# A change to a kernel

A Trainium2 kernel in raw Bass. Each change is traced through the code before it is run; then its result is given, and at the end why.

## The inputs

From the reference program:

~~~python
D_MODEL = 1024
BATCH = 1
SEQ = 256
DEPTH = 1
DEC_BATCH = 1
DEC_SEQ = 64
PAST_LEN = 512
CHUNK = 64
Q_BLOCK = 128
FOX_HD = 64
FOX_HEADS = (D_MODEL // 2) // FOX_HD
FOX_W = FOX_HEADS * FOX_HD
DIFF_HD = 64
DIFF_HEADS = (D_MODEL // 2) // (2 * DIFF_HD)
DIFF_W = DIFF_HEADS * 2 * DIFF_HD
MIX_WIDTH = FOX_W + DIFF_W
OFF_FQ = 0
OFF_FK = OFF_FQ + FOX_W
OFF_FV = OFF_FK + FOX_W
OFF_FF = OFF_FV + FOX_W
OFF_DQ = OFF_FF + FOX_HEADS
OFF_DK = OFF_DQ + DIFF_W
OFF_DV = OFF_DK + DIFF_W
IN_COLS = OFF_DV + DIFF_W
NUM_BUCKETS = 32
MAX_DISTANCE = 128
N_EXPERTS = 32
TOP_K = 4
D_FF = D_MODEL
SWIGLU_LIMIT = 7.0
SWIGLU_ALPHA = 1.702
PLE_DIM = 256
NORM_EPS = 1e-6
SUBLN_EPS = 1e-5
NEG_INF = -1e30
FORGET_BIAS_INIT = 2.0
kernel_name = "fox_diff_hybrid_moe_stream_step"
_drawn_inputs = setup_inputs
def setup_inputs(seed: int = 0) -> dict:
    key = jax.random.key(seed)
    ks = iter(jax.random.split(key, 40))
    f32 = jnp.float32
    def nrm(shape, scale=1.0):
        return jax.random.normal(next(ks), shape, f32) * scale
    inp = {}
    inp["x_prompt"] = nrm((BATCH, SEQ, D_MODEL))
    inp["x_sample"] = nrm((DEC_BATCH, DEC_SEQ, D_MODEL))
    inp["p_prompt"] = nrm((DEPTH, BATCH, SEQ, PLE_DIM))
    inp["p_sample"] = nrm((DEPTH, DEC_BATCH, DEC_SEQ, PLE_DIM))
    inp["cache_fox_k"] = nrm((DEPTH, DEC_BATCH, PAST_LEN, FOX_HEADS, FOX_HD))
    inp["cache_fox_v"] = nrm((DEPTH, DEC_BATCH, PAST_LEN, FOX_HEADS, FOX_HD))
    inp["cache_fox_logf"] = jax.nn.log_sigmoid(FORGET_BIAS_INIT + nrm((DEPTH, DEC_BATCH, PAST_LEN, FOX_HEADS)))
    inp["cache_diff_k"] = nrm((DEPTH, DEC_BATCH, PAST_LEN, DIFF_HEADS, 2, DIFF_HD))
    inp["cache_diff_v"] = nrm((DEPTH, DEC_BATCH, PAST_LEN, DIFF_HEADS, 2 * DIFF_HD))
    inp["g_mix"] = 1.0 + nrm((DEPTH, D_MODEL), 0.02)
    inp["w_in"] = nrm((DEPTH, D_MODEL, IN_COLS), D_MODEL ** -0.5)
    inp["b_forget"] = FORGET_BIAS_INIT + nrm((DEPTH, FOX_HEADS), 0.1)
    inp["diff_lambda"] = nrm((DEPTH, 4, DIFF_HD), 0.1)
    inp["diff_subln_g"] = 1.0 + nrm((DEPTH, 2 * DIFF_HD), 0.02)
    inp["rel_bias_table"] = nrm((NUM_BUCKETS, DIFF_HEADS), 0.1)
    inp["w_o"] = nrm((DEPTH, MIX_WIDTH, D_MODEL), MIX_WIDTH ** -0.5)
    inp["g_ffn"] = 1.0 + nrm((DEPTH, D_MODEL), 0.02)
    inp["w_router"] = nrm((DEPTH, D_MODEL, N_EXPERTS), D_MODEL ** -0.5)
    inp["b_router"] = nrm((DEPTH, N_EXPERTS), 0.01)
    inp["w_gate"] = nrm((DEPTH, N_EXPERTS, D_MODEL, D_FF), D_MODEL ** -0.5)
    inp["b_gate"] = nrm((DEPTH, N_EXPERTS, D_FF), 0.01)
    inp["w_up"] = nrm((DEPTH, N_EXPERTS, D_MODEL, D_FF), D_MODEL ** -0.5)
    inp["b_up"] = nrm((DEPTH, N_EXPERTS, D_FF), 0.01)
    inp["w_down"] = nrm((DEPTH, N_EXPERTS, D_FF, D_MODEL), D_FF ** -0.5)
    inp["b_down"] = nrm((DEPTH, N_EXPERTS, D_MODEL), 0.01)
    inp["g_ple"] = 1.0 + nrm((DEPTH, D_MODEL), 0.02)
    inp["w_ple_gate"] = nrm((DEPTH, D_MODEL, D_MODEL), D_MODEL ** -0.5)
    inp["w_ple_proj"] = nrm((DEPTH, PLE_DIM, D_MODEL), PLE_DIM ** -0.5)
    inp["g_final"] = 1.0 + nrm((D_MODEL,), 0.02)
    return inp
def setup_inputs(seed=0):
    import zlib
    import numpy as np
    out = dict(_drawn_inputs(seed))
    spreads = {}
    factors = {'b_gate': 8.0, 'b_up': 8.0, 'b_down': 8.0, 'g_ple': 44.966, 'g_final': 7.454}
    for name, (base, spread) in spreads.items():
        noise = np.random.default_rng([zlib.crc32(name.encode()), seed]).standard_normal(out[name].shape)
        drawn = base * np.exp(spread * noise) if base else spread * noise
        out[name] = jnp.asarray(drawn.astype(out[name].dtype))
    for name, factor in factors.items():
        out[name] = (out[name] * factor).astype(out[name].dtype)
    return out
~~~

## The kernel

This version passes the check below. Parts that the changes do not touch are left out, as marked.

~~~python
from contextlib import ExitStack
import itertools
import math
import numpy as np
import concourse.bass as bass
from concourse import mybir
F32 = mybir.dt.float32
BF16 = mybir.dt.bfloat16
I32 = mybir.dt.int32
U32 = mybir.dt.uint32
ALU = mybir.AluOpType
ACT = mybir.ActivationFunctionType
AXX = mybir.AxisListType.X
P = 128
D = 1024
DC = D // P
SEQ, DEC, PAST = 256, 64, 512
NTOK = SEQ + DEC
ROWS = [128, 128, 64]
COL = [64, 192, 0]
NT = 3
FH, HD = 8, 64
DH = 4
GW = 512
CHUNK = 64
OFF_FF = 3 * GW
# ... lines 27 to 41 left out
RIDERS = tuple(d + k + 1 for k, d in enumerate(DOUBLES))
# ... lines 43 to 49 left out
SC = [(0, 128), (128, 384), (384, 960)]
# ... lines 51 to 67 left out
def build(nc, A, O):
    ctx = ExitStack()
    with ctx:
# ... lines 71 to 74 left out
        ps = ctx.enter_context(nc.psum_tensor("ps", [P, 8, 512], F32))
        psf = ps[:, :, :].rearrange("p b n -> p (b n)")
        ring = sb("ring", [P, RING, DC * 512])
        early = sb("early", [P, 2, DC * 512])
        X = sb("X", [P, NT, D])
        H = sb("H", [P, NT, D])
        hT = sb("hT", [P, DC, NTOK])
        area = sb("area", [P, 9216])
        def piece(slot):
            return ring[:, slot, :].rearrange("p (c n) -> p c n", c=DC)
# ... lines 85 to 96 left out
        S = ring[:, 1, 0:4 * SW].rearrange("p (b n) -> p b n", b=4)
# ... lines 98 to 106 left out
        tokT = cut(GW).rearrange("p (c n s) -> p c n s", c=QC, n=2)
        actT = cut(GW).rearrange("p (c n s) -> p c n s", c=QC, n=2)
        tok_rows, gate, sig, up, act, yrow = [cut(GW) for _ in range(6)]
# ... lines 110 to 134 left out
        tokT_2 = cut(GW).rearrange("p (c n s) -> p c n s", c=QC, n=2)
# ... lines 136 to 148 left out
        wff = sb("wff", [P, DC, FH])
        wr = sb("wr", [P, DC, NE])
        br = sb("br", [P, NE])
        bf = sb("bf", [P, FH])
        subg = sb("subg", [P, P])
# ... lines 154 to 157 left out
        tabT = sb("tabT", [DH, NB])
        ss = sb("ss", [P, 4, NT])
        half = sb("half", [P, 12])
        ssd = sb("ssd", [P, NT, DH])
# ... lines 162 to 164 left out
        cc = sb("cc", [P, DH, NT])
# ... lines 166 to 180 left out
        bvec = ring[0:DH, 2, 3072:3840]
        zvec = ring[0:DH, 1, 0:768]
# ... lines 183 to 185 left out
        wout = [piece(3), piece(4)]
        wple = early[:, :, :].rearrange("p b n -> p (b n)").rearrange("p (c n) -> p c n", c=DC)
# ... lines 188 to 194 left out
        yscr = nc.dram_tensor("expert_rows", [NTOK * TOPK * 2, GW], F32, kind="Internal").ap()
        cscr = nc.dram_tensor("running_logs", [FH, KEYS], F32, kind="Internal").ap()
        rvec = nc.dram_tensor("rel_vector", [DH, 768], F32, kind="Internal").ap()
        rscr = nc.dram_tensor("rel_by_distance", [DH, P, 769], F32, kind="Internal").ap()
# ... lines 199 to 208 left out
        hT_ps, hT_sb = sem("hT_ps"), sem("hT_sb")
# ... lines 210 to 213 left out
        kr_ps, kr_sb = sem("kr_ps"), sem("kr_sb")
        s_ps, s_sb, exp_ok, prob_ok = sem("s_ps"), sem("s_sb"), sem("exp_ok"), sem("prob_ok")
        pt_ps, pt_sb, o_ps, o_sb = sem("pt_ps"), sem("pt_sb"), sem("o_ps"), sem("o_sb")
        sub_ss, sub_rstd, mixed_ok = sem("sub_ss"), sem("sub_rstd"), sem("mixed_ok")
# ... lines 218 to 236 left out
        OFF = {(1, "q"): OFF_D, (1, "k"): OFF_D + GW, (1, "v"): OFF_D + 2 * GW, (0, "q"): 0, (0, "k"): GW, (0, "v"): 2 * GW}
# ... lines 238 to 249 left out
        CHUNKS = [i for i, (x, kind, m) in enumerate(PRODUCTS) if kind != "v"]
# ... lines 251 to 254 left out
        def chunk(k):
            o = (k % CHUNK_SLOTS) * DC * P
            return chunks[:, o:o + DC * P].rearrange("p (c n) -> p c n", c=DC)
# ... lines 258 to 265 left out
        UNITS = [(1, u // 2, u % 2) for u in range(8)] + [(0, h // 2, h % 2) for h in range(8)]
        OUTS = [(2 * i, 2 * i + 1) for i in range(DH)] + [(8 + h,) for h in range(FH)]
        OUT_OF = {u: i for i, us in enumerate(OUTS) for u in us}
        NU, NO = len(UNITS), len(OUTS)
        PAIRS = NU // 2
        def outs_of(p):
            return [i for i, us in enumerate(OUTS) if 0 <= p < PAIRS and us[0] // 2 == p]
# ... lines 273 to 287 left out
        def _(sp):
            sp.dma_start(X[:, 0:2, :], A["x_prompt"][0].rearrange("(t p) n -> p t n", p=P)).then_inc(x_in, 16)
            sp.dma_start(X[0:DEC, 2, :], A["x_sample"][0]).then_inc(x_in, 16)
            for x, n in enumerate(("cache_fox_k", "cache_diff_k")):
# ... lines 292 to 298 left out
            def load_values(x):
                sp.dma_start(wv, w_in[:, :, OFF[x, "v"]:OFF[x, "v"] + GW]).then_inc(wv_in, 16)
            for k in range(4):
                load_chunk(k)
            load_values(1)
            for k in range(4, CHUNK_SLOTS):
                load_chunk(k)
            for x, n in enumerate(("cache_fox_v", "cache_diff_v")):
                sp.dma_start(vcache[x], A[n].rearrange(RE[n], p=P)).then_inc(vc_in, 16)
            def load(e, s, into=None, done=None):
                src = wexp[s // 2][bass.ds(e, 1), s % 2].rearrange("a p c n -> (a p) c n") if not isinstance(e, int) else wexp[s // 2][e, s % 2]
                sp.dma_start((ring if into is None else into)[:, s, :].rearrange("p (c n) -> p c n", c=QC), src).then_inc((done or wst)[s], 16)
            def wait_used(i, s):
                sp.wait_ge(piece_used, lin(i, PPI, s + 1))
            def load_logs(h):
                if h >= 2:
                    sp.wait_ge(s_sb, 2 * DH + h - 1)
                sp.dma_start(logs[:, h % 2, :], cscr[h:h + 1, :].to_broadcast([P, KEYS])).then_inc(logs_in[h % 2], 16)
            sp.wait_ge(ct_sb, 1)
            sp.dma_start(cscr[:, :], CT).then_inc(logs_out, 16)
            sp.wait_ge(logs_out, 16)
            load_logs(0)
            load_logs(1)
            sp.wait_ge(u_ps, EARLY)
            load_values(0)
            for k in range(CHUNK_SLOTS, len(CHUNKS)):
                sp.wait_ge(u_ps, CHUNKS[k - CHUNK_SLOTS] + 1)
                load_chunk(k)
            for h in range(2, FH):
                load_logs(h)
# ... lines 329 to 335 stand in the diff
            sp.wait_ge(out_dma, OUT_PRE)
            load(0, 0)
            sp.wait_ge(mixed_ok, 1)
            sp.wait_ge(o_ps, NO)
            for s in (1, 2, 5):
                load(0, s)
            sp.wait_ge(wo_ps, 2 * NT)
            for s in (3, 4):
                load(0, s)
            for s in range(2):
                load(1, s, early, ahead)
            for s in range(2):
                wait_used(FIRST, s)
                load(2, s)
            for s in range(2, PPI):
                wait_used(FIRST, s)
                load(1, s)
            sp.wait_ge(items_ok, 1)
            def loaded(i):
                return sp.value_load(loadtab[0:1, bass.ds(lin(i, 1), 1)], min_val=0, max_val=NE - 1)
            def load_around(i, between=None):
                e = loaded(item(i, 1))
                for s in range(2, PPI):
                    if s == 4 and between is not None:
                        sp.dma_start(wple[:, between * 4:between * 4 + 4, :],
                                     w_gate_rows[:, between * 4:between * 4 + 4, :]).then_inc(tail_in[0], 16)
                    wait_used(i, s)
                    load(e, s)
                e = loaded(item(i, 2))
                for s in range(2):
# ... lines 366 to 398 left out
            sp.dma_start(O["y_prompt"][0].rearrange("(t p) n -> p t n", p=P), H[:, 0:2, :]).then_inc(y_out, 16)
            sp.wait_ge(rows_ok, 4 * NT)
            sp.dma_start(O["y_sample"][0], H[0:DEC, 2, :]).then_inc(y_out, 16)
            sp.wait_ge(y_out, 32)
        @block.gpsimd
        def _(pool):
# ... lines 405 to 425 left out
            def power(tile, width, scale, eps, src_sem, src_n, dst_sem):
                pool.wait_ge(src_sem, src_n)
                link(g.tensor_scalar(tile, tile, scale, eps, ALU.mult, ALU.add))
# ... lines 429 to 438 left out
            for b, lo, hi in ranges:
                lo, hi = lo - first, hi - first + 1
                last = g.tensor_scalar(bvec[:, lo:hi], zvec[:, lo:hi], tabT[:, b:b + 1], None, ALU.add)
# ... lines 442 to 444 left out
            g.dma_start(rscr.rearrange("h p n -> p h n")[:, :, 0:768], rvec.unsqueeze(0).to_broadcast([P, DH, 768])).then_inc(rel_rows, 16)
            pool.wait_ge(rel_rows, 16)
            skew = bass.AP(rscr.tensor, P - 1, [[768, P], [769 * P, DH], [1, BW]])
# ... lines 448 to 451 left out
            for t in range(NT):
                r = ROWS[t]
                power(ssd[0:r, t, :], DH, 1.0 / P, SUB_EPS, sub_ss, t + 1, sub_rstd)
# ... lines 455 to 458 left out
            pool.wait_ge(kr_sb, 16)
# ... lines 460 to 462 left out
            pool.wait_ge(o_sb, NO)
# ... lines 464 to 496 left out
        def _(act_e):
# ... lines 498 to 504 left out
            for i, nm in enumerate(("g_mix", "g_ffn", "g_ple")):
# ... lines 506 to 508 left out
            def squares(k, t):
                r = ROWS[t]
                s.activation(H[0:r, t, :], X[0:r, t, :], ACT.Square, accum_out=ss[0:r, k, t:t + 1]).then_inc(sumsq, 1)
            def evac_T(k, gi):
                for j, c in enumerate((4, 5, 6, 7, 0, 1, 2, 3)):
                    act_e.wait_ge(hT_ps, DC * k + j + 1)
                    s.activation(hT[:, c, :], ps[:, c, 0:NTOK], ACT.Copy, scale=gT[:, 8 * gi + c:8 * gi + c + 1]).then_inc(hT_sb, 1)
# ... lines 516 to 520 left out
            s.dma_start(subg[:, :], A["diff_subln_g"].to_broadcast([P, P])).then_inc(small_in, 16)
# ... lines 522 to 543 left out
                ins.then_inc(u_sb, 1)
            for i in range(BEFORE):
                evac_product(i)
            act_e.wait_ge(zabs, 2)
            s.activation(lam[:, 2:4], lam[:, 0:2], ACT.Exp).then_inc(lse, 1)
            def evac_PT(i):
                act_e.wait_ge(pt_ps, i + 1)
                if i >= 2:
                    act_e.wait_ge(o_ps, i - 1)
                s.activation(PTs[:, i % 2, 0:384], ps[:, 4, 0:384], ACT.Copy)
                s.activation(PTs[:, i % 2, 384:640], ps[:, 5, 0:256], ACT.Copy)
                s.activation(PTs[0:64, i % 2, 640:704], ps[0:64, 5, 256:320], ACT.Copy).then_inc(pt_sb, 1)
            def evac_O(i):
                act_e.wait_ge(o_ps, i + 1)
                w, c0 = (P, GW + i * P) if i < DH else (HD, (i - DH) * HD)
                for t in range(NT):
                    r = ROWS[t]
                    u = OUTS[i][0]
                    last = s.activation(H[0:r, t, c0:c0 + w], ps[0:r, out_bank(i), t * P:t * P + w], ACT.Copy,
                                        scale=ri[0:r, u, t:t + 1])
                last.then_inc(o_sb, 1)
            def exponents(u):
                act_e.wait_ge(s_sb, u + 1)
                for t in range(NT):
                    r = ROWS[t]
                    v = S[0:r, u % 4, SC[t][0]:SC[t][1]]
                    last = s.activation(v, v, ACT.Exp, bias=mx[0:r, u, t:t + 1], accum_out=rs[0:r, u, t:t + 1])
                last.then_inc(exp_ok, 1)
            for p in range(PAIRS + 1):
                fills = iter(range(FILLED[p], FILLED[p + 1]))
# ... lines 574 to 589 stand in the diff
                    evac_O(o)
                for i in fills:
                    evac_product(i)
            for j, c in enumerate((4, 5, 6, 7, 0, 1, 2, 3)):
                act_e.wait_ge(hT_ps, DC + j + 1)
                s.activation(hT[:, c, :], ps[:, c, 0:NTOK], ACT.Copy).then_inc(hT_sb, 1)
            for t in range(NT):
                act_e.wait_ge(x1_ok, 2 * (t + 1))
                squares(1, t)
            for t in range(NT):
                r = ROWS[t]
                act_e.wait_ge(top_ok, t + 1)
                s.activation(w4[0:r, t, :], top[0:r, t, 0:TOPK], ACT.Exp, bias=wsum[0:r, 0, t:t + 1],
                             accum_out=wsum[0:r, 1, t:t + 1]).then_inc(w_exp, 1)
            def token_rows(i):
                act_e.wait_ge(rows_ps, lin(i, 1, 1))
                s.activation(tok_rows, ps[:, ROWS_BANK, :], ACT.Copy).then_inc(rows_sb, 1)
            def gate_sigmoid(i):
                act_e.wait_ge(g_sb, lin(i, 1, 1))
                s.activation(sig, gate, ACT.Sigmoid, scale=ALPHA).then_inc(sig_ok, 1)
            def act_columns(i):
                act_e.wait_ge(actT_ps, lin(i, 1, 1))
                s.activation(actT.rearrange("p c n s -> p (c n s)"), ps[:, ACT_BANK, :], ACT.Copy).then_inc(actT_ok, 1)
            def down_rows(i):
                act_e.wait_ge(yrow_free, lin(i, 1, 1))
                s.activation(yrow, ps[:, Y_BANK, :], ACT.Copy).then_inc(y_sb, 1)
            def trip(i, ld=None):
                gate_sigmoid(i)
                token_rows(item(i, 1))
                act_columns(i)
# ... lines 620 to 654 left out
            def evac_tile(t):
                r = ROWS[t]
                act_e.wait_ge(hT_ps, 2 * DC + t + 1)
                for c in range(DC):
                    ins = s.activation(hT[:, c, COL[t]:COL[t] + r], ps[:, 4 + c // 4, (c % 4) * P:(c % 4) * P + r],
                                       ACT.Copy, scale=gT[:, 16 + c:17 + c])
                ins.then_inc(hT_sb, 1)
# ... lines 662 to 665 left out
            for t in range(NT):
                r = ROWS[t]
                for h in range(2):
                    act_e.wait_ge(gt_ps, 2 * t + h + 1)
                    src = ps[0:r, gate_bank(t) + h, :] if t < 2 else down(ps[:, gate_bank(t), :], h)
                    s.activation(tsig[0:r, h * GW:(h + 1) * GW], src, ACT.Sigmoid).then_inc(tg_ok, 1)
# ... lines 672 to 676 left out
        def _(pe):
            T = nc.tensor
            def mm(out, lhsT, rhs, first, last):
                return T.matmul(out, lhsT, rhs, start=first, stop=last)
# ... lines 681 to 683 left out
            def rows_to_T(k, order, guard):
                for c in order:
                    guard(c)
                    for t in range(NT):
                        r = ROWS[t]
                        last = T.transpose(ps[:, c, COL[t]:COL[t] + r], H[0:r, t, c * P:(c + 1) * P], ident[0:r, 0:r])
                    last.then_inc(hT_ps, 1)
# ... lines 691 to 700 left out
            rows_to_T(0, (4, 5, 6, 7, 0, 1, 2, 3), lambda c: pe.wait_ge(kc_sb, c + 1) if c < 4 else None)
            cached_keys(1, lambda m: pe.wait_ge(hT_sb, m + 1))
            pe.wait_ge(hT_sb, DC)
            pe.wait_ge(ff_in, 32)
            pe.wait_ge(kc_sb, 7)
            for t in range(NT):
                r = ROWS[t]
                for c in range(DC):
                    last = mm(ps[0:r, 6, t * FH:(t + 1) * FH], hT[:, c, COL[t]:COL[t] + r], wff[:, c, :], c == 0, c == DC - 1)
            last.then_inc(ff_ps, 1)
            def cumsums():
# ... lines 712 to 714 left out
                for i in range(4):
                    mm(ps[0:FH, 5, i * P:PAST], LC[:, i, :], upto[:, 0:PAST - i * P], i == 0, i == 3)
                for i in range(4):
                    mm(ps[0:FH, 6, 0:DEC], LC[:, i, :], ones[:, 0:DEC], i == 0, False)
                mm(ps[0:FH, 6, 0:DEC], LF[0:DEC, 2, :], upto[0:DEC, 0:DEC], False, True)
                mm(ps[0:FH, 6, DEC:DEC + SEQ], LF[:, 0, :], upto[:, 0:SEQ], True, False)
                mm(ps[0:FH, 6, DEC + P:DEC + SEQ], LF[:, 1, :], upto[:, 0:P], False, True)
                q = NTOK
                mm(ps[:, 6, q:q + FH], upto[:, 0:P], LF[:, 0, :], True, True)
                mm(ps[:, 6, q + FH:q + 2 * FH], ones[:, :], LF[:, 0, :], True, False)
                mm(ps[:, 6, q + FH:q + 2 * FH], upto[:, 0:P], LF[:, 1, :], False, True)
                for i in range(4):
                    mm(ps[0:DEC, 6, q + 2 * FH:q + 3 * FH], ones[:, 0:DEC], LC[:, i, :], i == 0, False)
                mm(ps[0:DEC, 6, q + 2 * FH:q + 3 * FH], upto[0:DEC, 0:DEC], LF[0:DEC, 2, :], False, True).then_inc(ct_ps, 1)
            def project(i):
# ... lines 730 to 740 left out
                for c in range(DC):
                    if kind != "v":
                        last = mm(ps[:, b, 0:NTOK], chunk(k)[:, c, :], hT[:, c, :], c == 0, c == DC - 1)
                    elif m < 2:
                        last = mm(ps[:, b, :], hT[:, c, COL[m]:COL[m] + P], wv[:, c, :], c == 0, c == DC - 1)
                    else:
                        for n in range(2):
                            last = mm(down(ps[:, b, 0:256], n), hT[:, c, 0:DEC], wv[:, c, n * 256:(n + 1) * 256], c == 0, c == DC - 1)
# ... lines 749 to 753 left out
            def scores(p):
# ... lines 755 to 759 left out
                for t in range(NT):
                    lo, hi = SC[t]
                    key0 = {0: PAST + DEC, 1: PAST + DEC, 2: 0}[t]
                    cuts = [lo] + ([512] if lo < 512 < hi else []) + [hi]
                    for a0, a1 in zip(cuts, cuts[1:]):
                        parts.append((t, a0, a1, key0 + a0 - lo))
                for n, (t, a0, a1, k0) in enumerate(parts):
                    r = ROWS[t]
                    for hb in range(2):
                        pb, o = 64 * hb, 512 * score_bank(hb)
                        last = mm(psf[0:r, o + a0:o + a1], qT[x][pb:pb + HD, m, COL[t]:COL[t] + r], kT[x][pb:pb + HD, m, k0:k0 + a1 - a0], True, True)
                        if n == len(parts) - 1:
                            last.then_inc(s_ps, 1)
            def transpose_probs(i):
                pe.wait_ge(prob_ok, i + 1)
                if i >= 1:
                    pe.wait_ge(pt_sb, i)
                B = S[:, OUTS[i][0] % 4, :]
                for j in range(3):
                    T.transpose(ps[:, 4, j * P:(j + 1) * P], B[:, j * P:(j + 1) * P], ident[:, :])
                for j in range(4):
                    T.transpose(ps[:, 5, j * DEC:(j + 1) * DEC], B[0:DEC, 384 + j * P:384 + (j + 1) * P], ident[0:DEC, 0:DEC])
                T.transpose(ps[0:DEC, 5, 4 * DEC:5 * DEC], B[0:DEC, 896:960], ident[0:DEC, 0:DEC]).then_inc(pt_ps, 1)
            def values(i):
                x, w, c0 = (1, P, i * P) if i < DH else (0, HD, (i - DH) * HD)
                pe.wait_ge(pt_sb, i + 1)
                b = out_bank(i)
                if i == 9:
                    pe.wait_ge(u_sb, len(PRODUCTS))
                elif i > 0:
                    pe.wait_ge(o_sb, i - 1 if i > 9 else i)
                PT = PTs[:, i % 2, :]
                mm(ps[:, b, 0:w], PT[:, 0:P], vnew[x][:, 0, c0:c0 + w], True, True)
                mm(ps[:, b, P:P + w], PT[:, P:2 * P], vnew[x][:, 0, c0:c0 + w], True, False)
                mm(ps[:, b, P:P + w], PT[:, 2 * P:3 * P], vnew[x][:, 1, c0:c0 + w], False, True)
# ... lines 795 to 804 stand in the diff
                    for t in range(NT):
                        r = ROWS[t]
                        last = T.transpose(ps[0:r, g8 % 4, t * P:(t + 1) * P], kT[x][:, m, PAST + COL[t]:PAST + COL[t] + r], ident[:, :])
                    last.then_inc(kr_ps, 1)
            for p in range(PAIRS + 1):
                if p < PAIRS:
                    scores(p)
                if p == 1:
                    pe.wait_ge(u_sb, EARLY)
# ... lines 814 to 819 stand in the diff
                    transpose_probs(o)
                    for i in itertools.islice(fills, 1):
                        project(i)
# ... lines 823 to 838 stand in the diff
                    for h in range(2):
                        last = mm(down(ps[:, 4, :], h), hT[:, c, 0:DEC], wout[h][:, c, :], c == 0, c == DC - 1)
                        if c == DC - 1:
                            last.then_inc(wo_ps, 1)
            def normed_to_T(t):
                r = ROWS[t]
                if t > 0:
                    pe.wait_ge(hn_sb, t)
                for c in range(DC):
                    pe.wait_ge(x1_ok, 2 * t + 1 + c // 4)
                    last = T.transpose(ps[:, 6 + c // 4, (c % 4) * P:(c % 4) * P + r], X[0:r, t, c * P:(c + 1) * P], ident[0:r, 0:r])
                last.then_inc(hn_ps, 1)
            def logits(t):
                r = ROWS[t]
                pe.wait_ge(hn_sb, t + 1)
                pe.wait_ge(x1_ok, t + 1)
# ... lines 855 to 861 stand in the diff
            project_out(1, 0)
            normed_to_T(0)
            project_out(1, 1)
            pe.wait_ge(small_in, 16 * 6)
            logits(0)
            normed_to_T(1)
            project_out_sample()
            logits(1)
            normed_to_T(2)
            logits(2)
            def positions(t, t2):
                r = ROWS[t]
                pe.wait_ge(mask_ok, t2 + 1)
                return mm(ps[0:r, POS_BANKS[t], t * NE:(t + 1) * NE], (ones if t2 < t else below)[0:ROWS[t2], 0:r], mask[0:ROWS[t2], t2, :], t2 == 0, t2 == t)
            def counts(t):
                r = ROWS[t]
                pe.wait_ge(mask_ok, t + 1)
                return mm(ps[:, COUNT_BANK, NT * NE:NT * NE + 1], mask4[0:r, t, :], ones[0:r, 0:1], t == 0, t == NT - 1)
            pe.wait_ge(x1_ok, 2 * NT)
            for t, t2 in ((0, 0), (1, 0), (1, 1), (2, 0), (2, 1)):
                positions(t, t2)
            for t in range(NT):
                pe.wait_ge(mask_ok, t + 1)
                if t == 2:
                    counts(0)
                    counts(1)
                    positions(2, 2).then_inc(pos_ps, 1)
                last = mm(ps[:, TAB_BANK, 0:NE], ones[0:ROWS[t], :], mask[0:ROWS[t], t, :], t == 0, t == NT - 1)
            last.then_inc(tally_ps, 1)
            counts(2).then_inc(need_ps, 1)
            def gather(i):
                pe.wait_ge(pick_ok, lin(i, 1, 1))
                for t in range(NT):
                    r = ROWS[t]
                    for n in range(2):
                        last = mm(down(ps[:, ROWS_BANK, :], n), pick[0:r, t, :], H[0:r, t, n * GW:(n + 1) * GW], t == 0, t == NT - 1)
                last.then_inc(rows_ps, 1)
                for t in range(NT):
                    r = ROWS[t]
                    for n in range(2):
                        last = mm(down(ps[:, NUM_BANK, 0:1], n), pick[0:r, t, :], slotc[0:r, t:t + 1], t == 0, t == NT - 1)
# ... lines 903 to 910 left out
            def bias(r, b):
                for n in range(2):
                    mm(down(ps[:, b, :], n), sel, bparts[:, r, n * GW:(n + 1) * GW], True, False)
            def rows_of(w, s, stat, b):
                w = w[:, s, :].rearrange("p (c n) -> p c n", c=QC)
                for c in range(QC):
                    for n in range(2):
                        last = mm(down(ps[:, b, :], n), stat[:, c, s % 2, :], w[:, c, n * GW:(n + 1) * GW], False, s % 2 == 1 and c == QC - 1)
# ... lines 919 to 992 left out
            def tables():
                pe.wait_ge(pair_ok, 1)
                mm(ps[0:1, TAB_BANK, 128:128 + EXTRA], eid, pairs, True, True)
                mm(ps[:, TAB_BANK, 160:160 + EXTRA], pair_of, pairs, True, True).then_inc(table_ps, 1)
# ... lines 997 to 999 left out
            mm(ps[:, TAB_BANK, 100:101], below[:, :], need, True, True)
            mm(ps[0:1, TAB_BANK, 101:102], need, ones[:, 0:1], True, True).then_inc(rank_ps, 1)
# ... lines 1002 to 1017 left out
            for c in range(2):
                for t in range(NT):
                    r = ROWS[t]
                    last = T.transpose(ps[:, c, COL[t]:COL[t] + r], prow[0:r, t, c * P:(c + 1) * P], ident[0:r, 0:r])
# ... lines 1022 to 1024 left out
            def tile_to_T(t):
                r = ROWS[t]
                pe.wait_ge(rows_ok, 2 * NT + t + 1)
                for c in range(DC):
                    last = T.transpose(ps[:, 4 + c // 4, (c % 4) * P:(c % 4) * P + r], H[0:r, t, c * P:(c + 1) * P], ident[0:r, 0:r])
                last.then_inc(hT_ps, 1)
            def project_ple(t):
# ... lines 1032 to 1034 left out
                for h in range(2):
                    for c in range(2):
                        last = mm(ps[0:r, ple_bank(t) + h, :], pT[:, c, COL[t]:COL[t] + r], wproj[:, c, h * GW:(h + 1) * GW], c == 0, c == 1)
# ... lines 1038 to 1044 left out
            for t in range(NT):
                r = ROWS[t]
                pe.wait_ge(hT_sb, 2 * DC + t + 1)
                if t == 0:
                    pe.wait_ge(tail_in[0], 32)
                if t == 2:
                    for c in range(DC):
                        for h in range(2):
                            last = mm(down(ps[:, gate_bank(t), :], h), hT[:, c, 0:DEC], wple[:, c, h * GW:(h + 1) * GW], c == 0, c == DC - 1)
                            if c == DC - 1:
                                last.then_inc(gt_ps, 1)
                    continue
                for h in range(2):
                    for c in range(DC):
                        last = mm(ps[0:r, gate_bank(t) + h, :], hT[:, c, COL[t]:COL[t] + r], wple[:, c, h * GW:(h + 1) * GW], c == 0, c == DC - 1)
# ... lines 1060 to 1063 left out
        def _(dve):
# ... lines 1065 to 1071 left out
            def scaled_rows(k, t):
                r = ROWS[t]
                dve.wait_ge(rstd_ok, NT * k + t + 1)
                return V.tensor_scalar(H[0:r, t, :], X[0:r, t, :], ss[0:r, k, t:t + 1], None, ALU.mult)
# ... lines 1076 to 1081 left out
            for g8 in range(8):
                dve.wait_ge(kc_ps, g8 + 1)
                V.tensor_copy(kT[g8 // 4][:, g8 % 4, 0:PAST], ps[:, g8, :]).then_inc(kc_sb, 1)
# ... lines 1085 to 1091 left out
            V.scalar_tensor_tensor(z[:, 1, :], z[:, 0, :], -1.0, z[:, 0, :], ALU.mult, ALU.max).then_inc(zabs, 1)
            dve.wait_ge(lse, 1)
            V.scalar_tensor_tensor(LF[:, :, :].rearrange("p t h -> p (t h)"), z[:, 0, :], 0.0, z[:, 3, :], ALU.min, ALU.subtract).then_inc(lf_ok, 1)
            for i in range(2):
                ins = V.tensor_tensor(dlam[:, 128 * i:128 * i + 64], dlam[:, 128 * i:128 * i + 64], dlam[:, 128 * i + 64:128 * i + 128], ALU.mult)
# ... lines 1097 to 1106 left out
            link(V.tensor_scalar(subg[:, :], subg[:, :], 1.0 - LAMBDA_INIT, None, ALU.mult))
            dve.wait_ge(rel_in, 16)
            link(V.memset(relb[0:CHUNK, :, 576:640], NEG))
            def new_key_rows():
                for g8 in range(8):
                    x, m = g8 // 4, g8 % 4
                    dve.wait_ge(kr_ps, g8 + 1)
                    V.tensor_copy(krow[x][:, 0:2, m * P:(m + 1) * P],
                                  ps[:, g8 % 4, 0:2 * P].rearrange("p (t n) -> p t n", t=2)).then_inc(kr_sb, 1)
                    V.tensor_copy(krow[x][0:DEC, 2, m * P:(m + 1) * P], ps[0:DEC, g8 % 4, 2 * P:3 * P]).then_inc(kr_sb, 1)
            def scores(u):
                x, m, hb = UNITS[u]
                dve.wait_ge(s_ps, u + 1)
# ... lines 1120 to 1122 left out
                h = u - 2 * DH
# ... lines 1124 to 1137 left out
                        r = ROWS[t]
                        own = S[0:r, u % 4, SC[t][1] - r:SC[t][1]]
                        ins = V.tensor_tensor(own, own, causal[0:r, PAST:PAST + r], ALU.add)
                    link(ins)
                for t in range(NT):
                    r = ROWS[t]
                    ins = V.tensor_reduce(mx[0:r, u, t:t + 1], S[0:r, u % 4, SC[t][0]:SC[t][1]], AXX, ALU.max)
                link(ins)
                for t in range(NT):
                    r = ROWS[t]
                    ins = V.tensor_scalar(mx[0:r, u, t:t + 1], mx[0:r, u, t:t + 1], -1.0, None, ALU.mult)
                ins.then_inc(s_sb, 1)
            def weights(i):
                us = OUTS[i]
                dve.wait_ge(exp_ok, us[-1] + 1)
                for u in us:
                    for t in range(NT):
                        r = ROWS[t]
                        ins = V.reciprocal(ri[0:r, u, t:t + 1], rs[0:r, u, t:t + 1])
                if len(us) == 1:
                    ins.then_inc(prob_ok, 1)
                    return
                link(ins)
                for t in range(NT):
                    r = ROWS[t]
                    ins = V.scalar_tensor_tensor(cc[0:r, i, t:t + 1], rs[0:r, us[0], t:t + 1], lam[0:r, 1:2], ri[0:r, us[1], t:t + 1], ALU.mult, ALU.mult)
                link(ins)
                for t in range(NT):
                    r = ROWS[t]
                    c = slice(*SC[t])
# ... lines 1168 to 1173 stand in the diff
                    weights(o)
                if p == 5:
                    dve.wait_ge(o_sb, DH)
                    for t in range(NT):
                        r = ROWS[t]
                        if t == 2:
                            dve.wait_ge(sub_ss, 1)
                        for hh in range(DH):
                            v = H[0:r, t, GW + hh * P:GW + (hh + 1) * P]
# ... lines 1183 to 1196 stand in the diff
            link(V.tensor_copy(parts, bias32))
            for k in (2, 1):
                v = bias32[0:k * NE, :]
                link(V.tensor_tensor(v, v, parts[0:k * NE, :], ALU.subtract))
                ins = V.tensor_copy(parts[0:k * NE, :], v)
                if k == 2:
                    link(ins)
            ins.then_inc(bias_part, 1)
            def add_out(t, h):
                r = ROWS[t]
                dve.wait_ge(wo_ps, 2 * t + h + 1)
                src = ps[0:r, 2 * t + h, :] if t < 2 else down(ps[:, 4, :], h)
                V.tensor_tensor(X[0:r, t, h * GW:(h + 1) * GW], src, X[0:r, t, h * GW:(h + 1) * GW], ALU.add).then_inc(x1_ok, 1)
            def normed_T(t):
                r = ROWS[t]
                dve.wait_ge(hn_ps, t + 1)
                V.tensor_tensor(hT[:, :, COL[t]:COL[t] + r], psf[:, 6 * 512:8 * 512].rearrange("p (c n) -> p c n", n=P)[:, :, 0:r],
                                gT[:, 8:16].unsqueeze(2).to_broadcast([P, DC, r]), ALU.mult).then_inc(hn_sb, 1)
            def route(t):
                r = ROWS[t]
                dve.wait_ge(lg_ps, t + 1)
                dve.wait_ge(rstd_ok, NT + t + 1)
                link(V.scalar_tensor_tensor(L[0:r, t, :], ps[0:r, t, 0:NE], ss[0:r, 1, t:t + 1], br[0:r, :], ALU.mult, ALU.add))
                link(V.max(out=top[0:r, t, :], in_=L[0:r, t, :]))
                link(V.max_index(out=topi[0:r, t, :], in_max=top[0:r, t, :], in_values=L[0:r, t, :]))
                link(V.tensor_copy(topf[0:r, t, :], topi[0:r, t, :]))
                V.tensor_scalar(wsum[0:r, 0, t:t + 1], top[0:r, t, 0:1], -1.0, None, ALU.mult).then_inc(top_ok, 1)
                link(V.tensor_scalar(masks[0:r, 0, t, :], iota_e[0:r, :], topf[0:r, t, 0:1], None, ALU.is_equal))
                for k in range(1, TOPK):
                    ins = V.scalar_tensor_tensor(masks[0:r, k, t, :], iota_e[0:r, :], topf[0:r, t, k:k + 1], masks[0:r, k - 1, t, :], ALU.is_equal, ALU.add)
# ... lines 1227 to 1253 left out
            for t in range(NT):
                r = ROWS[t]
                ins = V.tensor_scalar(slotv[0:r, t, 0:NE], place[0:r, t, :], -1.0, tok4[0:r, t:t + 1], ALU.mult, ALU.add)
# ... lines 1257 to 1259 left out
            for t in range(NT):
                r = ROWS[t]
                ins = V.scalar_tensor_tensor(posm[0:r, t, 0:NE], ps[0:r, POS_BANKS[t], t * NE:(t + 1) * NE], 1.0, mask[0:r, t, :], ALU.add, ALU.mult)
# ... lines 1263 to 1272 left out
            def row_table(i):
                dve.wait_ge(num_ps, lin(i, 1, 1))
                V.tensor_scalar(rowtab[:, bass.ds(lin(i, 1), 1)], ps[:, NUM_BANK, 0:1], 2.0, far[:, 0:1], ALU.mult, ALU.add).then_inc(rownum_ok, 1)
            def token_columns(i, tokT=tokT):
                dve.wait_ge(tokT_ps, lin(i, 1, 1))
                g = gE[:, :, :].rearrange("p h c -> p c h").unsqueeze(3).to_broadcast([P, QC, 2, SLOTS])
                V.tensor_tensor(tokT, ps[:, TOK_BANK, :].rearrange("p (c n s) -> p c n s", c=QC, n=2), g, ALU.mult).then_inc(tok_ok, 1)
            def expert_of(i):
                return i[1] if i[0] is None and i[1] < STATIC else dve.value_load(itemtab[0:1, bass.ds(lin(i, 1), 1)], min_val=0, max_val=NE - 1)
            def gate_rows(i, b):
                V.tensor_scalar(gate, ps[:, b, :], LIMIT, None, ALU.min).then_inc(g_sb, 1)
                dve.wait_ge(sig_ok, lin(i, 1, 1))
                V.tensor_tensor(gate, gate, sig, ALU.mult)
            def act_rows(i, b):
                V.tensor_scalar(up, ps[:, b, :], LIMIT, -LIMIT, ALU.min, ALU.max).then_inc(up_sb, 1)
                dve.wait_ge(up_sb, lin(i, 1, 1))
                V.scalar_tensor_tensor(act, up, 1.0, gate, ALU.add, ALU.mult).then_inc(act_ok, 1)
# ... lines 1290 to 1303 left out
            def double(k):
# ... lines 1305 to 1312 left out
                V.tensor_tensor(gate, gate, sig, ALU.mult)
# ... lines 1314 to 1329 left out
            def exchange(place, e):
                V.tensor_scalar(swap, iota_e, float(place), None, ALU.is_equal)
                V.tensor_scalar(there, order, e, None, ALU.is_equal)
                V.tensor_scalar(moved[:, 0:1], order[:, place:place + 1], -1.0, e, ALU.mult, ALU.add)
                link(V.tensor_scalar(moved[:, 1:2], order[:, place:place + 1], e, None, ALU.subtract))
                link(V.scalar_tensor_tensor(here, swap, moved[:, 0:1], order, ALU.mult, ALU.add))
                link(V.scalar_tensor_tensor(order, there, moved[:, 1:2], here, ALU.mult, ALU.add))
            dve.wait_ge(tally_ps, 1)
            V.tensor_copy(order, iota_e)
            link(V.scalar_tensor_tensor(score, ps[:, TAB_BANK, 0:NE], float(NE), iota_e, ALU.mult, ALU.add))
            link(V.scalar_tensor_tensor(score, iota_e, float(STATIC), score, ALU.is_ge, ALU.mult))
# ... lines 1341 to 1347 left out
            V.scalar_tensor_tensor(need, covered, 0.0, need, ALU.is_equal, ALU.mult).then_inc(need_ok, 1)
# ... lines 1349 to 1353 left out
            V.tensor_scalar(pairs, iota_x, rank, need, ALU.is_equal, ALU.mult).then_inc(pair_ok, 1)
# ... lines 1355 to 1364 left out
            for k in range(ND + 1):
                lo, hi = starts[k], starts[k + 1]
                V.tensor_copy(tabf[0:1, lo + k:hi + k], order[0:1, lo:hi])
                if k < ND:
                    V.tensor_copy(tabf[0:1, hi + k:hi + k + 1], two[0:1, k:k + 1])
# ... lines 1370 to 1373 left out
            for t in range(NT):
# ... lines 1375 to 1377 left out
                ins = V.tensor_scalar(w4[0:r, t, :], w4[0:r, t, :], wsum[0:r, 2, t:t + 1], None, ALU.mult)
# ... lines 1379 to 1398 left out
            def combine(t):
                r = ROWS[t]
                for k in range(TOPK):
                    dve.wait_ge(yg[t][k], 16)
                    ins = V.scalar_tensor_tensor(X[0:r, t, :], Yg[t][0:r, k, :], w4[0:r, t, k:k + 1], X[0:r, t, :], ALU.mult, ALU.add)
# ... lines 1404 to 1406 left out
            def close(t):
                r = ROWS[t]
                dve.wait_ge(rstd_ok, 3 * NT + t + 1)
                V.scalar_tensor_tensor(H[0:r, t, :], X[0:r, t, :], ss[0:r, 3, t:t + 1], gfin[0:r, :], ALU.mult, ALU.mult).then_inc(rows_ok, 1)
# ... lines 1411 to 1414 left out
            for t in range(NT):
                r = ROWS[t]
                dve.wait_ge(pj_sb, t + 1)
                for h in range(2):
                    dve.wait_ge(tg_ok, 2 * t + h + 1)
                    c = slice(h * GW, (h + 1) * GW)
                    tlink(V.tensor_tensor(tsig[0:r, c], ple[0:r, t, c], tsig[0:r, c], ALU.mult))
# ... lines 1422 to 1434 left out
_OUTS = [("y_prompt", (1, SEQ, D)), ("y_sample", (1, DEC, D)),
         ("fk_p", (1, 1, SEQ, GW)), ("fv_p", (1, 1, SEQ, GW)), ("logf_p", (1, 1, SEQ, FH)),
         ("dk_p", (1, 1, SEQ, GW)), ("dv_p", (1, 1, SEQ, GW)),
         ("fk_s", (1, 1, DEC, GW)), ("fv_s", (1, 1, DEC, GW)), ("logf_s", (1, 1, DEC, FH)),
         ("dk_s", (1, 1, DEC, GW)), ("dv_s", (1, 1, DEC, GW))]
_SHAPES = {"fk": (FH, HD), "fv": (FH, HD), "dk": (DH, 2, HD), "dv": (DH, 2 * HD)}
def kernel(**inputs):
# ... lines 1442 to 1444 left out
    arrays, ins, outs = {}, {}, {}
# ... lines 1446 to 1448 left out
        ins[name] = nc.dram_tensor("in_" + name, arr.shape, F32, kind="ExternalInput").ap()
    for name, shape in _OUTS:
        outs[name] = nc.dram_tensor("out_" + name, shape, F32, kind="ExternalOutput").ap()
    build(nc, ins, outs)
# ... lines 1453 to 1460 left out
~~~

## The check

Each version is built for the chip and then run in the instruction-level simulator with its race detector on. The run must end, and the outputs must be finite and agree with the reference within bounds. A version can fail by a data race, a semaphore race, a deadlock, NaN or inf, wrong values, a read of memory that it has not written, or a refusal by the build. The simulator fills memory that was never written with NaN and refuses most reads of bytes that still belong to an earlier tile.

## Change 1, to the kernel above

~~~diff
--- before.py
+++ after.py
@@ -329,7 +329,7 @@
             sp.wait_ge(u_ps, len(PRODUCTS))
             for h in range(2):
                 sp.dma_start(wout[h], w_o[:, :, h * GW:(h + 1) * GW]).then_inc(wout_in, 16)
-            sp.wait_ge(kr_ps, 8)
+            sp.wait_ge(s_ps, NU)
             for r, nm in enumerate(("b_gate", "b_up", "b_down")):
                 for k in range(3):
                     sp.dma_start(bias32[k * NE:(k + 1) * NE, r * D:(r + 1) * D], A[nm][0]).then_inc(bias_in, 16)
@@ -574,16 +574,20 @@
                 outs = outs_of(p - 1)
                 for i in itertools.islice(fills, 1):
                     evac_product(i)
-                last = p == PAIRS - 1
-                if p < PAIRS and not last:
-                    exponents(2 * p)
+                if p >= PAIRS - 1:
+                    for j, o in enumerate(outs):
+                        evac_PT(o)
+                    for j, o in enumerate(outs):
+                        if p < PAIRS:
+                            exponents(2 * p + j)
+                        evac_O(o)
+                    continue
+                exponents(2 * p)
                 if not outs:
                     exponents(1)
                 for j, o in enumerate(outs):
                     evac_PT(o)
-                    if j == 0 and last:
-                        exponents(2 * p)
-                    if j == 0 and p < PAIRS:
+                    if j == 0:
                         exponents(2 * p + 1)
                     for i in itertools.islice(fills, 1):
                         evac_product(i)
@@ -795,10 +799,10 @@
                 for j in range(4):
                     mm(ps[0:DEC, b, 2 * P:2 * P + w], PT[:, 384 + j * DEC:384 + (j + 1) * DEC], vcache[x][:, j, c0:c0 + w], j == 0, False)
                 mm(ps[0:DEC, b, 2 * P:2 * P + w], PT[0:DEC, 640:704], vnew[x][0:DEC, 2, c0:c0 + w], False, True).then_inc(o_ps, 1)
-            def new_key_rows():
+            def new_key_rows(lo, hi):
                 pe.wait_ge(u_sb, len(PRODUCTS))
                 pe.wait_ge(s_sb, NU)
-                for g8 in range(8):
+                for g8 in range(lo, hi):
                     x, m = g8 // 4, g8 % 4
                     if g8 >= 4:
                         pe.wait_ge(kr_sb, 2 * (g8 - 3))
@@ -814,6 +818,17 @@
                     pe.wait_ge(ct_sb, 1)
                     pe.wait_ge(vc_in, 32)
                 fills = iter(range(FILLED[p], FILLED[p + 1]))
+                if p >= PAIRS - 1:
+                    first_out, second_out = outs_of(p - 1)
+                    transpose_probs(first_out)
+                    if p == PAIRS:
+                        new_key_rows(0, 4)
+                    transpose_probs(second_out)
+                    values(first_out)
+                    if p == PAIRS:
+                        new_key_rows(4, 8)
+                    values(second_out)
+                    continue
                 for i in itertools.islice(fills, 1):
                     project(i)
                 for o in outs_of(p - 1):
@@ -823,16 +838,19 @@
                     values(o)
                 for i in fills:
                     project(i)
-                if p == PAIRS - 1:
-                    new_key_rows()
-            pe.wait_ge(o_sb, NO)
+            def out_rows_guard(c):
+                if c >= 6:
+                    pe.wait_ge(o_sb, NO + c - 7)
+                if c == 0:
+                    pe.wait_ge(kr_sb, 16)
             pe.wait_ge(mixed_ok, 1)
-            pe.wait_ge(kr_sb, 16)
-            rows_to_T(1, (4, 5, 6, 7, 0, 1, 2, 3), lambda c: None)
+            rows_to_T(1, (4, 5, 6, 7, 0, 1, 2, 3), out_rows_guard)
             def project_out(t, h):
                 r = ROWS[t]
-                for c in range(DC):
-                    last = mm(ps[0:r, 2 * t + h, :], hT[:, c, COL[t]:COL[t] + r], wout[h][:, c, :], c == 0, c == DC - 1)
+                for j, c in enumerate((4, 5, 6, 7, 0, 1, 2, 3)):
+                    if t == 0 and h == 0:
+                        pe.wait_ge(hT_sb, DC + max(j, 4) + 1)
+                    last = mm(ps[0:r, 2 * t + h, :], hT[:, c, COL[t]:COL[t] + r], wout[h][:, c, :], j == 0, j == DC - 1)
                 last.then_inc(wo_ps, 1)
             def project_out_sample():
                 for c in range(DC):
@@ -855,7 +873,6 @@
                 for c in range(DC):
                     last = mm(ps[0:r, t, 0:NE], hT[:, c, COL[t]:COL[t] + r], wr[:, c, :], c == 0, c == DC - 1)
                 last.then_inc(lg_ps, 1)
-            pe.wait_ge(hT_sb, 2 * DC)
             pe.wait_ge(wout_in, 32)
             project_out(0, 0)
             project_out(0, 1)
@@ -1168,6 +1185,14 @@
                     ins = V.scalar_tensor_tensor(S[0:r, us[0] % 4, c], S[0:r, us[1] % 4, c], cc[0:r, i, t:t + 1], S[0:r, us[0] % 4, c], ALU.mult, ALU.add)
                 ins.then_inc(prob_ok, 1)
             for p in range(PAIRS):
+                if p == 7:
+                    dve.wait_ge(sub_rstd, NT)
+                    for t in range(NT):
+                        r = ROWS[t]
+                        for hh in range(DH):
+                            v = H[0:r, t, GW + hh * P:GW + (hh + 1) * P]
+                            ins = V.scalar_tensor_tensor(v, v, ssd[0:r, t, hh:hh + 1], subg[0:r, :], ALU.mult, ALU.mult)
+                    ins.then_inc(mixed_ok, 1)
                 scores(2 * p)
                 scores(2 * p + 1)
                 for o in outs_of(p):
@@ -1183,14 +1208,6 @@
                             ins = V.scalar_tensor_tensor(squares_of[0:r, t % 2, hh * P:(hh + 1) * P], v, 1.0, v, ALU.mult, ALU.mult,
                                                          accum_out=ssd[0:r, t, hh:hh + 1])
                         ins.then_inc(sub_ss, 1)
-                if p == 7:
-                    dve.wait_ge(sub_rstd, NT)
-                    for t in range(NT):
-                        r = ROWS[t]
-                        for hh in range(DH):
-                            v = H[0:r, t, GW + hh * P:GW + (hh + 1) * P]
-                            ins = V.scalar_tensor_tensor(v, v, ssd[0:r, t, hh:hh + 1], subg[0:r, :], ALU.mult, ALU.mult)
-                    ins.then_inc(mixed_ok, 1)
             new_key_rows()
             parts = bparts.rearrange("p r n -> p (r n)")
             dve.wait_ge(bias_in, 16 * 9)
~~~

### Trace

1. Hunks in order.
- SP: the guard before the `bias32` loads goes from `kr_ps` 8 to `s_ps` NU.
- ACT: pairs p=7 and p=8 get their own order of `evac_PT`, `exponents`, `evac_O`. This touches PTs, S, H, PSUM 4 and 5, the out banks, `pt_sb`, `exp_ok` and `o_sb`.
- PE: `new_key_rows` takes a range (banks 0-3).
- PE: new branch for p>=7, with no `project`.
- PE: `rows_to_T(1)` gets `out_rows_guard`; `project_out` changes c order and waits per chunk.
- PE: `pe.wait_ge(hT_sb, 2 * DC)` removed.
- DVE: the `mixed_ok` block moves to the head of p=7.

2. Constants. UNITS holds 16 units, so NU=16 and PAIRS=8. OUTS holds 4+8, so NO=12. `outs_of(6)` is [8, 9] and `outs_of(7)` is [10, 11]. The unpack `first_out, second_out = outs_of(p - 1)` therefore gets two values at both p=7 and p=8, and ACT's `exponents(2 * p + j)` gives 14 and 15.

3. Do the new branches skip projections still due at p=7? FILLED is left out, but need fixes it. In the old order `scores(7)` read q and k of x=0, m=3 before any p=7 fill, and values(4), at p=5, read `vnew[0]` for all three row tiles. Every product is thus issued before p=7, and the remaining fills are empty on PE and ACT alike. The question closes there.

4. PE and ACT at p=7.
- PE: transpose(8) waits `prob_ok` 9 and `pt_sb` 8; transpose(9) waits 10 and `pt_sb` 9; values(8) waits `pt_sb` 9 and `o_sb` 8; values(9) waits `pt_sb` 10 and `u_sb` full.
- ACT: evac_PT(8) needs `pt_ps` 9 and `o_ps` 7; evac_PT(9) needs `pt_ps` 10 and `o_ps` 8, which is values(7), issued at p=6. Then come exponents(14), evac_O(8), exponents(15), evac_O(9).
- DVE: `prob_ok` 10 comes from weights(9) at p=6, on `exp_ok` 14, which ACT gave at p=6. scores(14) and scores(15) need only `s_ps` 15 and 16 among printed waits, and PE's scores(7) precede the transposes.
No cycle appears.

5. PE and ACT at p=8.
- transpose(10) needs `prob_ok` 11 and `pt_sb` 10; `prob_ok` 11 follows from exponents(14).
- new_key_rows(0, 4) needs `s_sb` 16, given by DVE before weights.
- transpose(11) needs `pt_sb` 11, from evac_PT(10) on `o_ps` 9.
- values(10) needs `o_sb` 9, which is evac_O(8).
- new_key_rows(4, 8) waits `kr_sb` 2, 4, 6, 8. DVE reaches its own `new_key_rows` after weights(11), which needs `exp_ok` 16 from ACT at p=7, before ACT's p=8 work. DVE adds two per g8, so those values arrive.
- evac_PT(11) needs `o_ps` 10, which is values(9), issued at p=7.
- values(11) needs `pt_sb` 12 and `o_sb` 10, which is evac_O(9).
No deadlock. PTs slot 1 is overwritten for 11 only after values(9), through `o_ps` 10; slot 0 for 10 only after values(8), through `o_ps` 9.

6. Banks of the key transposes. g8 % 4 gives banks 0-3. Score rows are up to 960 columns, two banks per unit, and `s_sb` NU says DVE has finished with them. For g8>=4, `kr_sb` 2*(g8-3) covers both copies of the earlier occupant. Probabilities use banks 4 and 5. The old order already ran kr writes next to evac_O(8), evac_O(9) and values(10) without a kr guard, so the late out banks must lie outside 0-3.

7. Does `rows_to_T(1)` collide with reads of PSUM? c=4,5: banks 4 and 5 were last read by evac_PT(11), and values(11) waited `pt_sb` 12 earlier on PE. c=6 waits `o_sb` 11, meaning evac_O(10) is complete; c=7 waits 12. This is right if out 10 sits in bank 6 and out 11 in bank 7. `out_bank` is left out. The guards in `values` show two alternating banks from i=9 on: 10 reuses 8's, 11 reuses 9's. Printed lines do not say which is 6; the reverse assignment would let c=6 write the bank evac_O(11) reads. c=0 waits `kr_sb` 16, freeing banks 0-3.

8. Data of those transposes. c=4..7 read H columns 512 to 1023, written by evac_O(0..3) and rewritten by DVE under `mixed_ok`. c=0..3 read the fox columns; they are queued behind c=7's `o_sb` 12, so all of evac_O is done. ACT copies chunks to hT in the same order, adding `hT_sb` once each.

9. `project_out(0, 0)`. j=0..4 wait DC+5, and j=5,6,7 wait DC+6, 7, 8. At j=0 the write to bank 0 needs chunk c=0 evacuated; c=0 is fifth, count DC+5. That closes the bank, and each chunk read has count at least DC+j+1. After j=7 the count is 2*DC, so `project_out(0, 1)` and the others inherit the removed wait, including bank 4 for the sample and banks 6 and 7 for `normed_to_T`. start and stop follow j, so `first_mm` falls on c=4 as it should. The Trainium skill (PSUM page) says the first matmul of a group must carry that flag; it does.

10. The moved DVE block. `sub_rstd` NT comes from Pool's `power` after `sub_ss` 1..3, which DVE gives at p=5. Is ssd ready at the head of p=7? Pool's printed loop waits on nothing later. The writes H[..., GW:] are disjoint from ACT's fox columns (below 512), and the evacuations of outs 0-3 were awaited by `o_sb` DH at p=5. Squares read the same columns earlier on DVE, before `sub_ss`, hence before `sub_rstd`.

11. `mixed_ok` now comes early: who leaned on it? SP waits it and then `o_ps` NO before loading ring 1, 2, 5. values(11) follows prob_ok(12), both halves of the key transposes and all S transposes on PE, whose matmuls complete in program order. So S and the value tiles are finished. PE waits `mixed_ok` and separately the o_sb and kr_sb guards. No printed consumer loses cover.

12. `bias32` after `s_ps` 16. Its placement is left out. It cannot be in ring slots 1, 2 or 5, since those loads do not wait for DVE's split of it; `area` is a candidate. qT (2*4*320=2560) plus kT (2*4*832=6656) equals 9216, exactly `area`. If bias32's 3072 columns start at qT with kT next, they reach only kT[0] m=0 columns 0-511, the cached keys. new_key_rows reads from PAST=512 on, and cached keys are last read by scores, closed by `s_ps` NU. Another layout would make the DMA race with kr transposes. The lines cannot settle that; the printed counts fit the safe reading.

13. Weighing. No deadlock or count error was found. Two places rest on unseen placements: `out_bank` parity against c=6, and `bias32` against kT. Either would be a data race. Both new guards are exact for a consistent layout (6 for 10, 7 for 11; 3072 = 2560 + 512). The riskiest access is the bias DMA, closed by `sp.wait_ge(s_ps, NU)` under that layout. The forecast is a pass, with a data race as the alternative.

Verdict before the run: it passes the check (chance of passing: 77 in 100).

### Result

The version passed the check.

## Why change 1 passed

A near version failed with a data race:

~~~text
PsumBankConflict: PSUM bank conflict (core 0): Activation READ(ps) and the earlier PE WRITE(ps) both use PSUM bank 0, partitions 0-31, and nothing orders them: the earlier instruction is PE instruction #599 and engine Activation is only synchronized with PE instructions through #587.
Prior Instruction I-2012 :  PE Matmult wait:S[hT_sb]>=11 out=[dt.float32@ps_set:[[4096, 128], [1, 512]]] in=[dt.float32@ring_set+15360:[[24576, 128], [1, 512]], dt.float32@hT_set+1984:[[2560, 128], [1, 128]]] start_tensor_calc=False stop_tensor_calc=False tile_size=(128, 128) tile_position=(0, 0) 
[cut]
~~~

From that version to this one:

~~~diff
--- before.py
+++ after.py
@@ -850,5 +850,5 @@
                 for j, c in enumerate((4, 5, 6, 7, 0, 1, 2, 3)):
                     if t == 0 and h == 0:
-                        pe.wait_ge(hT_sb, DC + j + 1)
+                        pe.wait_ge(hT_sb, DC + max(j, 4) + 1)
                     last = mm(ps[0:r, 2 * t + h, :], hT[:, c, COL[t]:COL[t] + r], wout[h][:, c, :], j == 0, j == DC - 1)
                 last.then_inc(wo_ps, 1)
~~~

The place most easily broken is the first matmul of `project_out(0, 0)`. It writes `ps[0:r, 2 * t + h, :]`, bank 0 for t=0, h=0, with `start` at j=0. Bank 0 also holds the transposed chunk c=0 of `rows_to_T(1, ...)`, which ACT copies out with `s.activation(hT[:, c, :], ps[:, c, 0:NTOK], ...)`.

ACT's order is 4, 5, 6, 7, 0, 1, 2, 3, so chunk 0 is the fifth copy, finished at `hT_sb` DC + 5 = 13. With `DC + j + 1` the j=0 matmul waits only for 9, which covers its operand chunk 4 but not the bank it writes.

The near version's message shows that gap: an ACT read of bank 0 against a PE matmul with `wait:S[hT_sb]>=11`, which is j=2, writing 128 partitions by 512 columns. No order joins them, since 11 is below 13.

`DC + max(j, 4) + 1` holds j=0..4 at 13 and gives 14, 15, 16 for j=5, 6, 7. The deciding rule, that two engines on one bank and quadrant must be ordered, comes from the message and from the Trainium skill's PSUM page. That page describes a hardware error for overlapping accesses. The near version on a chip was not run.

The trace in hindsight. The forecast was right. Step 9 decided it: j=0 "needs chunk c=0 evacuated; c=0 is fifth, count DC+5", recounted as 13, and the last wait as 16, equal to the removed `2 * DC`. Steps 7 and 12 rest on left-out lines: step 7 on `out_bank`, step 12 on where `bias32` lies, argued from 2560 + 6656 = 9216 and 3072 - 2560 = 512. Steps 3 and 6 infer from need and from the earlier order. The pass shows no conflict reported in this run for either place; it does not print the layout.

To carry over. When one full wait is split into per-chunk waits before a matmul group, check each wait for the PSUM bank the first matmul overwrites, and whoever still reads it, as well as for the operand chunk.
